# A change to a kernel

A Trainium2 kernel in raw Bass. Each change is traced through the code before it is run; then its result is given, and at the end why.

## The inputs

From the reference program:

~~~python
D_MODEL = 1024
BATCH = 1
SEQ = 256
DEPTH = 4
N_MIXERS = 3
EPS = 1e-6
D_FF = -(-8 * D_MODEL // (3 * 256)) * 256
FOURIER_GROUP = 128
N_FOURIER_GROUPS = D_MODEL // FOURIER_GROUP
S5_GROUP = 16
S5_GROUPS = D_MODEL // S5_GROUP
S5_STATE = 64
S5_DT_MIN = 1e-3
S5_DT_MAX = 1e-1
HEAD_DIM = 64
HEADS_PER_GROUP = D_MODEL // HEAD_DIM
DILATED_GROUPS = ((128, 1), (512, 4), (2048, 16))
N_ATTN_GROUPS = len(DILATED_GROUPS)
N_ATTN_HEADS = N_ATTN_GROUPS * HEADS_PER_GROUP
QKV_WIDTH = N_ATTN_GROUPS * 3 * HEADS_PER_GROUP * HEAD_DIM
ATTN_OUT = HEADS_PER_GROUP * HEAD_DIM
NUM_BUCKETS = 32
MAX_DISTANCE = 1024
N_LAYERS_A = (DEPTH + 2) // 3
N_LAYERS_B = (DEPTH + 1) // 3
N_LAYERS_C = DEPTH // 3
DEPTH_2 = 2
SSD_HEADS = 16
SSD_HEAD_DIM = 64
D_SSD = SSD_HEADS * SSD_HEAD_DIM
SSD_GROUPS = 2
SSD_STATE = 128
SSD_CONV = 4
SSD_CHUNK = 256
CONV_DIM = D_SSD + 2 * SSD_GROUPS * SSD_STATE
ATT_HEADS = 8
ATT_HEAD_DIM = 128
D_ATT = ATT_HEADS * ATT_HEAD_DIM
IDX_HEADS = 8
def setup_inputs(seed=0):
    out = dict(first_inputs(seed))
    for name, value in second_inputs(seed + 1).items():
        if name != "x":
            out[name + "_2"] = value
    return out
def setup_inputs(seed=0):
    import zlib
    import numpy as np
    out = dict(_drawn_inputs(seed))
    spreads = {}
    factors = {'s5_lambda_re': 34.821,
     'attn_q_gain': 4.033,
     'attn_k_gain': 4.183,
     'norm_ffn1_2': 5.644,
     'norm_mix_2': 2.824,
     'conv_b_2': 11.276,
     'ssd_norm_2': 19.682,
     'norm_ffn2_2': 7.997,
     'final_norm_2': 8.055,
     'd_skip_2': 8.0}
    for name, (base, spread) in spreads.items():
        noise = np.random.default_rng([zlib.crc32(name.encode()), seed]).standard_normal(out[name].shape)
        drawn = base * np.exp(spread * noise) if base else spread * noise
        out[name] = jnp.asarray(drawn.astype(out[name].dtype))
    for name, factor in factors.items():
        out[name] = (out[name] * factor).astype(out[name].dtype)
    return out
~~~

## The kernel

This version passes the check below. Parts that the changes do not touch are left out, as marked.

~~~python
import itertools
from contextlib import ExitStack
import numpy as np
import concourse.bass as bass
from concourse import mybir
from concourse.alu_op_type import AluOpType as ALU
F32 = mybir.dt.float32
F32R = mybir.dt.float32r
ACT = mybir.ActivationFunctionType
AX = mybir.AxisListType
P = 128
D = 1024
S = 256
# ... lines 14 to 28 left out
HEADS = 16
E = 64
GROUPS = ((128, 1), (512, 4), (2048, 16))
NG = len(GROUPS)
BUCKETS = 32
MAX_DISTANCE = 1024
HB = 4
SSD_H = 16
SSD_P = 64
SSD_G = 2
# ... lines 39 to 45 left out
ROPE_D = P // 4
# ... lines 47 to 95 left out
def build(nc, A, out, stop=None):
# ... lines 97 to 99 left out
    for n, (st, after) in enumerate(zip(stages, stages[1:] + [{}])):
# ... lines 101 to 103 left out
    with ExitStack() as ctx:
        def sb(name, shape, dt=F32):
            return ctx.enter_context(nc.sbuf_tensor(name, shape, dt))
        def sem(name):
            return ctx.enter_context(nc.semaphore(name))
# ... lines 109 to 116 left out
        eps = sb("eps", [P, 1])
# ... lines 118 to 126 left out
        ident = sb("ident", [P, P])
# ... lines 128 to 130 left out
        bank = [psum[:, i, :] for i in range(8)]
# ... lines 132 to 190 left out
        e_loaded = sem("e_loaded")
        e_made = sem("e_made")
        e_stored = sem("e_stored")
        qk_sq_ready = sem("qk_sq_ready")
# ... lines 195 to 200 stand in the diff
        bias_loaded = [sem(f"bias_loaded{i}") for i in range(3)]
        sc_ready = sem("sc_ready")
        sc_biased = sem("sc_biased")
        max_ready = sem("max_ready")
# ... lines 205 to 209 left out
        pt_copied = sem("pt_copied")
        o_ready = sem("o_ready")
        o_copied = sem("o_copied")
# ... lines 213 to 283 left out
        NC = 8
# ... lines 285 to 287 left out
            def take(cls, n):
                cls.at += n
                return arena[:, cls.at - n:cls.at]
# ... lines 291 to 338 left out
        def s5_table(r, ahead, d, f):
            c0 = f * NC + d * NC // 2
            cols = slice(c0, c0 + NC // 2)
            if d == 0:
                tab = s5.pow[:, r, ahead:ahead + S5_T, cols]
            else:
                tab = s5.pow[:, r, S5_T - 1 + ahead:(ahead - 1 if ahead else None):-1, cols]
            return tab.rearrange("p k c -> p c k").unsqueeze(3).to_broadcast([P, NC // 2, S5_T, S5_P])
        def s5_over_rows(v, d, f):
            c0 = f * NC + d * NC // 2
            return v[:, c0:c0 + NC // 2, :].unsqueeze(2).to_broadcast([P, NC // 2, S5_T, S5_P])
        def s5_part(v, d):
            return v[:, d * NC // 2:(d + 1) * NC // 2, :].rearrange("p c (k m) -> p c k m", k=S5_T)
        assert all(d % 2 == 0 for _, d in GROUPS[1:]) and GROUPS[0][1] == 1
        UNITS = 2 * HB
# ... lines 354 to 361 stand in the diff
                return []
            more = PANELS - UNITS
            p = (hb + 1) * PANELS
            return list(range(p, p + more + 1)) if s == 0 else [p + more + s]
        def da_panel(p):
            hb, i = divmod(p, PANELS)
            return hb, i, hb * QK + i if i < QK else hb * NG + i - QK
        class da:
            at = 0
            @classmethod
            def take(cls, n):
                cls.at += n
                return arena[:, cls.at - n:cls.at]
# ... lines 375 to 381 stand in the diff
        da.bias = da.take(3 * NG * S).rearrange("p (b g k) -> p b g k", b=3, g=NG)
        da.pair_ones = da.take(P)
        da.gain = da.take(2 * NG)
        n_units = HEADS * 2
        da.stat = da.take(4 * n_units).rearrange("p (r u) -> p r u", r=4)
        e_at, e_w = 9 * S, 2 * S
        da.rel = arena[0:BUCKETS, e_at:e_at + NG * HEADS]
        e_at += NG * HEADS
        da.onehot = arena[0:BUCKETS, e_at:e_at + e_w]
        da.mask = arena[0:NG * HEADS, e_at + e_w:e_at + 2 * e_w]
        da.e = arena[0:NG * HEADS, e_at + 2 * e_w:e_at + 3 * e_w]
        assert e_at + 3 * e_w <= 4096
        e_dram = nc.dram_tensor("bias_by_distance", (NG * HEADS, 2 * S), F32, kind="Internal").ap()
# ... lines 395 to 398 left out
            def take(cls, n):
                cls.at += n
                assert cls.at <= arena.shape[1], cls.at
                return arena[:, cls.at - n:cls.at]
# ... lines 403 to 415 left out
        mx.col = mx.take(CONV_T * (CONV + 1) + KT + KT + 3)
        mx.convw = mx.col[:, 0:CONV_T * CONV].rearrange("p (c k) -> p c k", c=CONV_T)
# ... lines 418 to 439 left out
        mx.at = qi_at
# ... lines 441 to 444 left out
        mx.at = raw_at
        mx.yatt = mx.take(KT * S).rearrange("p (c s) -> p c s", c=KT)
        mx.pt = mx.take(2 * S).rearrange("p (b s) -> p b s", b=2)
# ... lines 448 to 454 left out
        RELUS = 8
# ... lines 456 to 472 left out
        def _(sp):
            sp.dma_start(x[:, :, :], A["x"].rearrange("(c p) t -> p c t", p=P)).then_inc(x_loaded, 16)
            sp.dma_start(gains[:, :], A["gains"]).then_inc(const_loaded, 16)
            sp.dma_start(ident[:, :], A["ident"]).then_inc(const_loaded, 16)
            sp.dma_start(s5.par, A["s5_lam"].rearrange("p (r c) -> p r c", r=3)).then_inc(const_loaded, 16)
            for n in range(SLOTS):
                sp.dma_start(raw[:, n, :], A["panels"][n]).then_inc(panel_loaded[n], 16)
# ... lines 480 to 484 left out
            def panel_rounds(first, count):
                with sp.Fori(0, count) as i:
                    for k in range(SLOTS):
                        sp.wait_ge(lo_ready, i * SLOTS + first * SLOTS + k + 1)
                        sp.dma_start(raw[:, k, :], A["panels"][bass.ds(i * SLOTS + (SLOTS + first * SLOTS + k), 1), :, :]
                                     .rearrange("o p n -> p (o n)")).then_inc(panel_loaded[k], 16)
            if any(st["kind"] == "s5" for st in stages):
# ... lines 492 to 494 left out
                for n in range(s5_n0 + 2, s5_n0 + 5):
# ... lines 496 to 502 left out
                    sp.dma_start(raw[:, n % SLOTS, :], A["panels"][n]).then_inc(panel_loaded[n % SLOTS], 16)
# ... lines 504 to 506 left out
            for n in range(SLOTS * (rounds + 1), n_panels + 1):
                sp.wait_ge(lo_ready, n - SLOTS + 1)
                sp.dma_start(raw[:, n % SLOTS, :], A["panels"][n]).then_inc(panel_loaded[n % SLOTS], 16)
# ... lines 510 to 520 left out
        def _(pool):
            pool.memset(ones[:, :], 1.0).then_inc(const_set, 1)
            pool.memset(eps[:, :], EPS).then_inc(const_set, 1)
            pool.memset(eps_head[:, :], E * EPS).then_inc(const_set, 1)
# ... lines 525 to 530 left out
            def dilated_mixer(st):
                pool.wait_ge(x_ready, st["xr"])
                pool.dma_start(da.pair_ones, A["pair_ones"]).then_inc(e_loaded, 16)
                pool.dma_start(da.gain, A["qk_gain"]).then_inc(e_loaded, 16)
                if mixes:
# ... lines 536 to 542 stand in the diff
                    pool.dma_start(da.bias[:, u % 3], src).then_inc(bias_loaded[u % 3], 16)
                if mixes:
                    rope_cosines()
            n_prep = 0
            def then(*ins):
                nonlocal n_prep
                for q in ins:
# ... lines 550 to 552 left out
            def s5_prepare():
# ... lines 554 to 575 left out
                for k in (1, 2, 4):
                    f0, f1 = (p[:, r, k].unsqueeze(1).to_broadcast([P, k, S5_G]) for r in range(2))
# ... lines 578 to 624 left out
            def mix_loads(st):
                pool.wait_ge(x_ready, st["xr"])
                i = st["i"]
                pool.dma_start(mx.col, A["mix_col"][i]).then_inc(mix_loaded, 16)
# ... lines 629 to 634 left out
            def turn_heads(st):
# ... lines 636 to 639 left out
                for r in range(KT):
# ... lines 641 to 645 left out
                    for half in range(2):
                        rows = [slice(m * ROPE_D // 2, (m + 1) * ROPE_D // 2) for m in (half, 1 - half)]
                        pool.dma_start(swap[rows[0]], part[rows[1]]).then_inc(halves_swapped, 16)
# ... lines 649 to 655 left out
            def s5_mixer(st):
# ... lines 657 to 665 left out
                for n, f in enumerate(W_POOL):
                    if n:
                        pool.wait_ge(s5_wp_ready, n)
                    for d in range(2):
# ... lines 670 to 679 left out
                        ins = pool.tensor_tensor(w_im, w_im, tmp[:, 1], ALU.subtract)
# ... lines 681 to 697 left out
        def _(a):
# ... lines 699 to 712 left out
            def norm(st):
                n = st["norm"]
                a.wait_ge(x_loaded, 16)
                if st["late"]:
# ... lines 717 to 719 left out
                    for b in range(4):
# ... lines 721 to 723 left out
                        for c in (2 * b, 2 * b + 1):
                            ins = a.activation(h_hi[:, c], x[:, c], ACT.Copy, scale=gains[:, n * KT + c:n * KT + c + 1])
# ... lines 726 to 798 left out
            def s5_mixer(st):
                def factors(f):
                    if f == 1:
                        a.wait_ge(lo_ready, st["n0"] + 2)
                    for q in range(4):
                        n = s5_use("T", f) + q
                        a.wait_ge(s5_fill, n + 1)
                        a.activation(s5.win[f % 2][:, 4 * q:4 * q + 4, :], s5_bank(n)[:, :].rearrange(
                            "p (m q) -> p m q", m=4), ACT.Copy).then_inc(s5_evac, 1)
                def lags(f):
                    n = s5_use("K", f)
                    a.wait_ge(s5_fill, n + 1)
                    a.activation(s5.kc, s5_bank(n)[:, 0:LAGS * S5_P], ACT.Copy).then_inc(s5_evac, 1)
                def toeplitz(f):
                    for q in range(2):
                        n = s5_use("C", f) + q
                        a.wait_ge(s5_fill, n + 1)
                        a.activation(s5.tc[:, :, 4 * q:4 * q + 4, :].rearrange("p g i m -> p i g m"), s5_bank(n)[:, :].rearrange(
                            "p (i g m) -> p i g m", i=4, g=KT), ACT.Copy).then_inc(s5_evac, 1)
                def inputs(f):
                    n = s5_use("I", f)
                    a.wait_ge(s5_fill, n + 1)
                    a.activation(s5.z[:, :, f * NC:(f + 1) * NC, :], s5_bank(n)[:, :].rearrange(
                        "p (r c k) -> p r c k", r=2, c=NC), ACT.Copy).then_inc(s5_evac, 1)
# ... lines 823 to 829 left out
                for b in (0, 2):
                    a.activation(s5.u[:, b].rearrange("p g f c -> p (g f c)"), bank[b][:, :], ACT.Copy).then_inc(s5_u_copied, 1)
# ... lines 832 to 838 left out
                for b in range(2):
                    a.activation(s5.zbd[:, b].rearrange("p r c n -> p (r c) n"), zeros[:, 0:2 * S5_C].bitcast(F32).unsqueeze(
                        1).to_broadcast([P, 2 * NC, 2 * S5_C]), ACT.Copy).then_inc(s5_zeroed, 1)
                for f in range(KT):
                    a.activation(h[:, f], h[:, f], ACT.Copy, scale=s5.d[:, f:f + 1]).then_inc(s5_hd_ready, 1)
# ... lines 844 to 846 left out
                for n, f in enumerate(W_ORDER):
                    if n >= 2:
                        a.wait_ge(s5_out_ready, n - 1)
                    for d in range(2):
                        for e in range(2):
# ... lines 852 to 854 left out
                            a.activation(s5.zbd[half, n % 2, :, 4 * d:4 * d + 4, at:at + S5_C - 1],
                                         z[:, :, :, 0:S5_C - 1] if d == 0 else z[:, :, :, S5_C - 2::-1],
                                         ACT.Copy).then_inc(s5_spread, 1)
                for b in range(4):
# ... lines 859 to 861 left out
                    a.activation(h_hi[:, 2 * b:2 * b + 2, :], h[:, 2 * b:2 * b + 2, :], ACT.Copy).then_inc(s5_g_hi_ready, 1)
# ... lines 863 to 870 left out
            def dilated_mixer(st):
                n0 = st["n0"]
                def evacuate(p):
                    hb, i, c = da_panel(p)
                    b = bank[p % 3]
                    a.wait_ge(panel_done, n0 + p + 1)
                    if i < QK:
                        if c >= 2:
                            a.wait_ge(qk_ss_ready, c - 1)
                        a.activation(da.sq[:, c % 2], b[:, :], ACT.Square).then_inc(qk_sq_ready, 1)
                        if hb >= 2:
                            a.wait_ge(sc_ready, UNITS * (hb - 1))
                        g, which = i // 2, i % 2
                        a.activation(da.qk[:, hb % 2, which, g], b[:, :].rearrange("p (m n) -> p m n", m=2), ACT.Copy,
                                     scale=da.gain[:, which * NG + g:which * NG + g + 1]).then_inc(qk_copied, 1)
                    else:
                        if hb >= 2:
                            a.wait_ge(o_ready, UNITS * (hb - 1))
                        a.activation(da.v[:, hb % 2, i - QK], b[:, :].rearrange("p (m n) -> p m n", m=2),
                                     ACT.Copy).then_inc(v_copied, 1)
                    if i % 2 == 0 and 2 <= i <= QK:
                        c, g = hb * QK + i - 2, i // 2 - 1
# ... lines 893 to 903 stand in the diff
                    a.activation(da.sc[:, u % 3], da.sc[:, u % 3], ACT.Exp, bias=da.stat[:, 1, u:u + 1],
                                 accum_out=da.stat[:, 2, u:u + 1]).then_inc(p_ready, 1)
                def copy_p(u):
                    a.wait_ge(pt_ready, u + 1)
                    if u >= 2:
# ... lines 909 to 918 stand in the diff
                a.wait_ge(e_loaded, 16 * 5)
                for p in range(PANELS):
                    split(n0 + p + 2)
                    evacuate(p)
                last = n_units - UNITS
                for u in range(last):
                    panels = da_panels(u)
                    if u:
                        copy_p(u - 1)
                    split(n0 + panels[0] + 2)
                    exp(u)
                    evacuate(panels[0])
# ... lines 931 to 951 stand in the diff
                for p in range(37, 40):
                    split(n0 + p + 2)
            def rope_sines():
# ... lines 955 to 960 left out
            def mixer(st):
# ... lines 962 to 968 left out
                def keep(dst, p, func=ACT.Copy):
# ... lines 970 to 974 left out
                def relus(us):
                    for u in us:
# ... lines 977 to 981 left out
                        a.activation(mx.relu[:, u % RELUS, 0:keys], bank[4 + u % 4][:, 0:keys], ACT.Relu,
                                     scale=E ** -0.5).then_inc(relu_ready, 1)
                def copy_xt(qs):
                    for q in qs:
                        a.wait_ge(xt_ready, 4 * i + q + 1)
                        a.activation(mx.xt[:, :, q * 2 * P:(q + 1) * 2 * P], bank[5 + q % 2][:, :].rearrange(
                            "p (t n) -> p t n", t=2), ACT.Copy).then_inc(xt_copied, 1)
# ... lines 989 to 993 left out
                def copy_p(u):
                    n, keys = units * i + u, (u % 2 + 1) * P
                    a.wait_ge(att_pt_ready, n + 1)
                    if u >= 2:
                        a.wait_ge(att_o_ready, n - 1)
                    a.activation(mx.pt[:, u % 2, 0:keys], bank[6][:, 0:keys], ACT.Copy).then_inc(att_pt_copied, 1)
                def copy_o(u):
                    head, qt = u // 2, u % 2
                    a.wait_ge(att_o_ready, units * i + u + 1)
                    a.activation(mx.yatt[:, head, qt * P:(qt + 1) * P], bank[7][:, u % 2 * P:(u % 2 + 1) * P],
                                 ACT.Copy).then_inc(att_o_copied, 1)
                def upper_ssd(bs):
                    for b in bs:
                        a.wait_ge(y_normed, 4 * i + b + 1)
                        a.activation(out_pair((h_hi, act_hi), False, b), mx.y[:, 2 * b:2 * b + 2, :],
                                     ACT.Copy).then_inc(y_hi_ready, 1)
                def upper_att(bs):
                    for b in bs:
                        a.wait_ge(att_o_copied, units * i + 4 * (b + 1))
                        a.activation(out_pair((h_hi, act_hi), True, b), mx.yatt[:, 2 * b:2 * b + 2, :],
                                     ACT.Copy).then_inc(att_hi_ready, 1)
# ... lines 1015 to 1021 left out
                a.activation(mx.dt[0], b[0:SSD_H, S:2 * S], ACT.Copy).then_inc(mix_copied, 1)
# ... lines 1023 to 1027 left out
                for p in range(XBC, Q):
# ... lines 1029 to 1034 left out
                    if p == XBC:
                        a.wait_ge(tok_ready, i + 1)
                        a.activation(mx.tok, bank[7][:, 0:2 * P].rearrange("p (t n) -> p t n", t=2), ACT.Copy).then_inc(tok_copied, 1)
                        a.activation(pick_head, ident[0:SSD_H, 0:SSD_H], ACT.Copy)
                        a.activation(cs_hi, mx.small[0:SSD_H, :], ACT.Copy).then_inc(cs_hi_ready, 1)
# ... lines 1040 to 1069 left out
                for p in range(Z + 3, OUT_ATT):
# ... lines 1071 to 1078 left out
                    if p == V + 1:
                        a.wait_ge(yss_ready, i + 1)
                        a.activation(mx.rms, bank[(Z + 2) % PROJ_BANKS][:, :].rearrange("p (g s) -> p g s", g=2), ACT.Sqrt,
                                     bias=eps[:, 0:1], scale=SSD_G / D).then_inc(yrms_ready, 1)
# ... lines 1083 to 1118 left out
        def _(v):
# ... lines 1120 to 1126 left out
            def late_lo(st, b):
                n = st["norm"]
                v.wait_ge(h_hi_ready, 4 * st["hs"] + b + 1)
                for c in (2 * b, 2 * b + 1):
                    ins = v.scalar_tensor_tensor(h_lo[:, c], x[:, c], gains[:, n * KT + c:n * KT + c + 1],
                                                 h_hi[:, c].bitcast(F32), ALU.mult, ALU.subtract)
                ins.then_inc(h_lo_ready, 1)
            def norm(st):
# ... lines 1135 to 1150 left out
                for b in range(5):
                    if b < 4:
                        for c in (2 * b, 2 * b + 1):
                            ins = v.scalar_tensor_tensor(h[:, c, :], x[:, c, :], gains[:, n * KT + c:n * KT + c + 1],
# ... lines 1155 to 1253 left out
            def s5_product(out_, m, k, f, ahead, sem_part, sem_done, n):
                if n:
                    v.wait_ge(sem_done, n)
                for d in range(2):
# ... lines 1258 to 1272 left out
                    ins = v.tensor_tensor(im, im, tmp[:, 1], ALU.add if k > 0 else ALU.subtract)
                    ins.then_inc(sem_part if d == 0 else sem_done, 1)
# ... lines 1275 to 1290 left out
            def s5_mixer(st):
# ... lines 1292 to 1315 left out
                for k in range(1, S5_C - 1):
# ... lines 1317 to 1322 left out
                    ins = v.tensor_tensor(z1, z1, m2, ALU.add)
                    ins.then_inc(s5_step, 1)
# ... lines 1325 to 1334 left out
                for half in range(2):
                    if half:
                        copy_y(2)
                    tiles = slice(4 * half, 4 * half + 4)
# ... lines 1339 to 1362 left out
            def dilated_mixer(st):
                n0 = st["n0"]
                def scale_due(p):
                    hb, i, _ = da_panel(p)
# ... lines 1367 to 1388 stand in the diff
                    for g, tile in enumerate(tiles):
                        cols = slice(at, at + tile.shape[1] * P)
                        at = cols.stop
                        ins = v.scalar_tensor_tensor(da.sc[:, u % 3, cols].rearrange("p (z j) -> p z j", j=P),
                                                     da_bank(u)[:, cols].rearrange("p (z j) -> p z j", j=P),
                                                     da.rq[:, hb % 2, g, m, qt, e:e + 1], tile, ALU.mult, ALU.add)
                    ins.then_inc(sc_biased, 1)
                    v.wait_ge(sc_biased, u + 1)
# ... lines 1397 to 1400 left out
                def scale_p(u):
                    v.wait_ge(p_ready, u + 1)
                    v.reciprocal(da.stat[:, 3, u:u + 1], da.stat[:, 2, u:u + 1]).then_inc(rden_ready, 1)
                    v.wait_ge(rden_ready, u + 1)
                    v.tensor_scalar(da.sc[:, u % 3], da.sc[:, u % 3], da.stat[:, 3, u:u + 1], None,
                                    ALU.mult).then_inc(p_scaled, 1)
                def lower(b):
                    v.wait_ge(o_hi_ready, b + 1)
# ... lines 1409 to 1424 stand in the diff
                split(n0 + 38)
                for u in range(last + 1, n_units + 1):
                    if u < n_units:
                        bias(u)
                    scale_p(u - 1)
                    if u - last <= BLOCKS - 1:
                        lower(u - last - 1)
                lower(BLOCKS - 1)
# ... lines 1433 to 1436 left out
            def mixer(st):
                nonlocal n_steps
                i, n0 = st["i"], st["n0"]
                def then(*ins):
                    nonlocal n_steps
                    for q in ins:
# ... lines 1443 to 1471 left out
                def add_scores(us):
                    for u in us:
# ... lines 1474 to 1477 left out
                        if hd == 0:
                            v.wait_ge(mix_step, n_steps)
                            ins = ts(sco, mx.relu[:, u % RELUS, 0:keys], mx.wi[:, qt, hd:hd + 1], None, ALU.mult)
                        else:
                            v.wait_ge(idx_added, n)
                            ins = stt(sco, mx.relu[:, u % RELUS, 0:keys], mx.wi[:, qt, hd:hd + 1], sco, ALU.mult, ALU.add)
                        ins.then_inc(idx_added, 1)
# ... lines 1485 to 1648 left out
        def _(t):
# ... lines 1650 to 1742 left out
            def s5_mixer(st):
                half = [slice(0, S5_N), slice(S5_N, P)]
                def take(n):
                    if n == 3:
                        t.wait_ge(rms_ready, st["hn"] + 1)
                    if n >= 4:
                        t.wait_ge(s5_evac, n - 3)
                    return s5_bank(n)
                def factors(f):
                    t.wait_ge(s5_v_ready, f + 1)
                    for q in range(4):
                        to = take(s5_use("T", f) + q)
# ... lines 1755 to 1758 left out
                def lags(f):
                    to = take(s5_use("K", f))
                    t.wait_ge(s5_cbd_loaded[f % 2], 16 * (f // 2 + 1))
                    for d in (1, 0):
                        at = 0 if d else (S5_T - 1) * S5_P
                        for r in range(2):
                            for pair in range(4):
                                rows = slice(pair * 2 * S5_P, (pair + 1) * 2 * S5_P)
# ... lines 1767 to 1771 left out
                def toeplitz(f):
                    t.wait_ge(s5_evac, s5_use("K", f) + 1)
                    for q in range(2):
                        to = take(s5_use("C", f) + q)
# ... lines 1776 to 1779 left out
                def inputs(f):
                    t.wait_ge(s5_evac, s5_use("T", f) + 4)
                    to = take(s5_use("I", f))
# ... lines 1783 to 1796 left out
                def rows_of_u():
                    for g in range(2):
                        for k in range(2):
                            for b in range(4):
                                rows = slice(b * 32, (b + 1) * 32)
# ... lines 1802 to 1822 left out
                def channels_of_y(v):
                    t.wait_ge(s5_y_copied, 2 * v + 2)
                    for k in range(2):
                        for g in range(2):
                            for tb in range(4):
                                rows = slice(tb * 32, (tb + 1) * 32)
                                for b in range(4):
                                    at = k * S + v * P
                                    last = t.matmul(bank[4 + tb][b * 32:(b + 1) * 32, at:at + P],
                                                    s5.pick[rows, k, (1 - g) * S5_P:(3 - g) * S5_P],
                                                    s5.y[rows, 4 * v:4 * v + 4, 2 * b + g, :],
# ... lines 1834 to 1864 left out
                    for k in range(KT):
                        last = mm3(o[:, m * COLS:(m + 1) * COLS], (h_hi[:, k, tokens[m]], h_lo[:, k, tokens[m]]),
                                   weights(n, k * COLS, COLS), k == 0, k == KT - 1)
                last.then_inc(panel_done, 1)
            def dilated_mixer(st):
                n0 = st["n0"]
                alone = n_units - UNITS
                def sums(c):
# ... lines 1873 to 1887 stand in the diff
                        _, i3, c3 = da_panel(p - 3)
                        t.wait_ge(qk_copied if i3 < QK else v_copied, c3 + 1)
                    o = bank[p % 3]
                    if i < QK:
                        project(n0 + p, 0, o=o, parts=None if p else (h_lo_ready, 4 * st["hs"]))
                    else:
# ... lines 1894 to 1912 stand in the diff
                        t.wait_ge(pt_copied, u)
                    for i in range(4):
# ... lines 1915 to 1931 stand in the diff
                    for c in tiles:
                        for m in range(2):
                            last = mm3(bank[k][:, m * S:(m + 1) * S], weights(n0 + 36 + k, c * COLS + m * P),
                                       (h_hi[:, c], h_lo[:, c]), c + m == 0, c == KT - 1)
                        if k == 3 and c in (1, 3, 5):
                            last.then_inc(h_free, 1)
                    if tiles[-1] == KT - 1:
                        last.then_inc(panel_done, 1)
                t.wait_ge(rms_ready, st["hn"] + 1)
                t.wait_ge(e_loaded, 16 * 5)
# ... lines 1942 to 1966 stand in the diff
            def mixer(st):
                i, n0 = st["i"], st["n0"]
                units = 2 * ATT_H
                def arrive(p):
                    if p >= PROJ_BANKS:
                        t.wait_ge(mix_copied, OUT_SSD * i + p - PROJ_BANKS + 1)
                    if p >= V:
                        project_tokens(n0 + p, bank[p % PROJ_BANKS], (slice(0, P), slice(P, S)))
# ... lines 1975 to 1989 left out
                def sums(j):
                    for e in range(2):
                        n = SSD_H * i + 2 * j + e
                        if j:
                            t.wait_ge(decay_arg, n - 1)
                        head = pick_head[:, 2 * j + e:2 * j + e + 1].to_broadcast([SSD_H, P])
                        t.matmul(bank[4 + e][:, 0:S], head, cs_hi, start=True, stop=False)
                        t.matmul(bank[4 + e][:, 0:S], head, cs_lo, start=False, stop=True).then_inc(cs_ready, 1)
# ... lines 1998 to 2009 left out
                def scores(u):
                    hd, qt = divmod(u, 2)
                    t.wait_ge(heads_turned, KT * i + 4 + hd // 2 + 1)
                    if u >= 2:
                        t.wait_ge(att_biased, units * i + u - 1)
                    t.matmul(bank[4 + u % 2][:, 0:(qt + 1) * P], mx.q[:, hd, qt * P:(qt + 1) * P],
                             mx.k[:, hd, 0:(qt + 1) * P], start=True, stop=True).then_inc(att_sc_ready, 1)
# ... lines 2017 to 2024 left out
                def out_(u):
                    hd, qt = divmod(u, 2)
                    t.wait_ge(mix_copied, OUT_SSD * i + V + hd // 2 + 1)
                    t.wait_ge(att_pt_copied, units * i + u + 1)
                    if u:
                        t.wait_ge(att_o_copied, units * i + u)
                    for k in range(qt + 1):
                        last = t.matmul(bank[7][:, u % 2 * P:(u % 2 + 1) * P], mx.v[:, k, hd * P:(hd + 1) * P],
                                        mx.pt[:, u % 2, k * P:(k + 1) * P], start=(k == 0), stop=(k == qt))
                    last.then_inc(att_o_ready, 1)
# ... lines 2035 to 2043 left out
                for p in range(XBC + 1, Q):
# ... lines 2045 to 2048 left out
                    for u in range(4 * (p - Q + 4), 4 * (p - Q + 5)) if p >= Q - 4 else ():
                        qt, hd = divmod(u, IDX_H)
                        rows = slice(hd % 2 * E, hd % 2 * E + E)
                        if u >= 4:
                            t.wait_ge(relu_ready, 2 * IDX_H * i + u - 3)
                        t.matmul(bank[4 + u % 4][:, 0:(qt + 1) * P], mx.qi[rows, hd // 2, qt * P:(qt + 1) * P],
                                 mx.ki[rows, 0:(qt + 1) * P], start=True, stop=True).then_inc(idx_ready, 1)
# ... lines 2056 to 2146 left out
def lay_out(inp):
    x = np.asarray(inp["x"])[0]
    a = {"x": np.ascontiguousarray(x.T)}
    panels = []
    rows = []
# ... lines 2152 to 2165 left out
    cols = []
# ... lines 2167 to 2251 left out
def kernel(**inputs):
    import concourse.bacc as bacc
    from concourse.bass_utils import run_bass_kernel_spmd
    data, panels = lay_out({name: np.asarray(value) for name, value in inputs.items()})
# ... lines 2256 to 2264 left out
~~~

## The check

Each version is built for the chip and then run in the instruction-level simulator with its race detector on. The run must end, and the outputs must be finite and agree with the reference within bounds. A version can fail by a data race, a semaphore race, a deadlock, NaN or inf, wrong values, a read of memory that it has not written, or a refusal by the build. The simulator fills memory that was never written with NaN and refuses most reads of bytes that still belong to an earlier tile. The race detector takes semaphore waits and drains, with what follows from them, as order. Queue order serves between TensorE's matmuls and transposes, except in the row-tile case below; on another engine it does not order a compute instruction's write after an earlier compute instruction's read, whatever the distance. It also counts as data races, when nothing orders them, two engines on one PSUM bank and 32-partition quadrant, reads included; two matmuls from different row tiles of one tiling mode into one bank and quadrant; and two Pool instructions in which different Q7 cores both read or both write the same 16 partitions, the cores being counted from each operand's start partition. A wait on an engine's compute instruction covers its earlier compute instructions. Most reads of SBUF or PSUM bytes last written under another tensor's name are refused, padding included.

## Change 1, to the kernel above

~~~diff
--- before.py
+++ after.py
@@ -195,6 +195,7 @@
         qk_ss_ready = sem("qk_ss_ready")
         qk_rms_ready = sem("qk_rms_ready")
         qk_rstd_ready = sem("qk_rstd_ready")
+        qk_wide_ready = sem("qk_wide_ready")
         qk_copied = sem("qk_copied")
         qk_ready = sem("qk_ready")
         v_copied = sem("v_copied")
@@ -354,8 +355,11 @@
         QK = 2 * NG
         PANELS = 3 * NG
         BLOCKS = HEADS // HB
+        def da_unit(u):
+            hb, m, qt, e = u // UNITS, u // 4 % 2, u // 2 % 2, u % 2
+            return hb, hb * HB + 2 * m + e, m, e, qt
         def da_bank(u):
-            return bank[3] if u >= (BLOCKS - 1) * UNITS and u % 2 else bank[4]
+            return bank[3 if u % 2 else 4]
         def da_panels(u):
             hb, s = divmod(u, UNITS)
             if hb + 1 == BLOCKS:
@@ -375,7 +379,8 @@
         da.qk = da.take(2 * 2 * NG * 2 * S).rearrange("p (b w g m s) -> p b w g m s", b=2, w=2, g=NG, m=2)
         da.v = da.take(2 * NG * 2 * S).rearrange("p (b g m s) -> p b g m s", b=2, g=NG, m=2)
         da.sq = da.take(2 * 2 * S).rearrange("p (b n) -> p b n", b=2)
-        da.rs = da.take(2 * 2 * S).rearrange("p (b n) -> p b n", b=2)
+        da.rk = da.take(2 * UNITS).rearrange("p (b n) -> p b n", b=2)
+        da.take(2 * 2 * S - 2 * UNITS)
         da.rq = da.take(2 * NG * UNITS).rearrange("p (b g m t e) -> p b g m t e", b=2, g=NG, m=2, t=2)
         da.sc = da.take(3 * 2 * S).rearrange("p (b n) -> p b n", b=3)
         da.pt = da.take(2 * 2 * S).rearrange("p (b n) -> p b n", b=2)
@@ -536,7 +541,7 @@
                     rope_angles()
                 pool.wait_ge(e_stored, 16)
                 for u in range(n_units):
-                    head, qt = u // 2, u % 2
+                    _, head, _, _, qt = da_unit(u)
                     if u >= 3:
                         pool.wait_ge(sc_biased, u - 2)
                     src = bass.AP(e_dram.tensor, head * 2 * S + qt, [[2, P], [HEADS * 2 * S, NG], [1, S]])
@@ -893,11 +898,11 @@
                         a.wait_ge(qk_ss_ready, c + 2)
                         if hb >= 2:
                             a.wait_ge(sc_biased, UNITS * (hb - 1))
-                        a.activation(da.rq[:, hb % 2, g].rearrange("p m t e -> p (m t e)"), bank[3][:, 0:UNITS], ACT.Sqrt,
+                        a.activation(da.rq[:, hb % 2, g].rearrange("p m t e -> p (m t e)"), bank[7][:, S:S + UNITS], ACT.Sqrt,
                                      bias=eps_head[:, 0:1]).then_inc(qk_rms_ready, 1)
                         if c >= 4:
                             a.wait_ge(qk_ready, c - 2)
-                        a.activation(da.rs[:, c // 2 % 2], bank[5][:, :], ACT.Sqrt, bias=eps[:, 0:1],
+                        a.activation(da.rk[:, c // 2 % 2], bank[7][:, S + UNITS:S + 2 * UNITS], ACT.Sqrt, bias=eps[:, 0:1],
                                      scale=1.0 / E).then_inc(qk_rms_ready, 1)
                 def exp(u):
                     a.wait_ge(neg_ready, u + 1)
@@ -909,10 +914,9 @@
                         a.wait_ge(o_ready, u - 1)
                     a.activation(da.pt[:, u % 2], bank[6][:, :], ACT.Copy).then_inc(pt_copied, 1)
                 def copy_o(u):
-                    head, qt = u // 2, u % 2
-                    rows = slice(head % 2 * E, head % 2 * E + E)
-                    a.wait_ge(o_ready, u + 1)
-                    a.activation(h[rows, head // 2, qt::2], bank[7][rows, 0:P], ACT.Copy).then_inc(o_copied, 1)
+                    _, head, _, _, qt = da_unit(u)
+                    a.wait_ge(o_ready, u + 2)
+                    a.activation(h[:, head // 2, qt::2], bank[7][:, 0:P], ACT.Copy).then_inc(o_copied, 2)
                 def upper(b):
                     a.wait_ge(o_copied, UNITS * (b + 1))
                     a.activation(h_hi[:, 2 * b:2 * b + 2, :], h[:, 2 * b:2 * b + 2, :], ACT.Copy).then_inc(o_hi_ready, 1)
@@ -931,21 +935,21 @@
                     for p in panels[1:]:
                         split(n0 + p + 2)
                         evacuate(p)
-                    if u:
-                        copy_o(u - 1)
+                    if u and u % 2 == 0:
+                        copy_o(u - 2)
                 copy_p(last - 1)
                 split(n0 + 38)
                 exp(last)
-                copy_o(last - 1)
+                copy_o(last - 2)
                 for b in range(BLOCKS - 1):
                     upper(b)
-                for u in range(last + 1, n_units + 2):
+                for u in range(last + 1, n_units + 1):
                     if u < n_units:
                         exp(u)
-                    if u - 1 < n_units:
-                        copy_p(u - 1)
-                    if u - 2 >= last:
-                        copy_o(u - 2)
+                    copy_p(u - 1)
+                    if u - 3 >= last and (u - 3) % 2 == 0:
+                        copy_o(u - 3)
+                copy_o(n_units - 2)
                 upper(BLOCKS - 1)
                 if mixes:
                     rope_sines()
@@ -1367,22 +1371,30 @@
                     if i % 2 == 0 or not 3 <= i <= QK + 1:
                         return
                     g, c = (i - 3) // 2, hb * QK + i - 3
-                    rq, rs, k = da.rq[:, hb % 2, g], da.rs[:, c // 2 % 2], da.qk[:, hb % 2, 1, g]
+                    rq, rk = da.rq[:, hb % 2, g], da.rk[:, c // 2 % 2]
                     v.wait_ge(qk_rms_ready, c + 2)
                     v.reciprocal(rq, rq).then_inc(qk_ready, 1)
-                    v.reciprocal(rs, rs).then_inc(qk_rstd_ready, 1)
-                    v.wait_ge(qk_rstd_ready, c // 2 + 1)
+                    v.reciprocal(rk, rk).then_inc(qk_rstd_ready, 1)
+                def scale_k(p):
+                    hb, i, _ = da_panel(p)
+                    if i % 2 or not 4 <= i <= QK + 2:
+                        return
+                    g, c = (i - 4) // 2, hb * QK + i - 4
+                    k = da.qk[:, hb % 2, 1, g].rearrange("p m (j z) -> p m z j", z=2)
+                    v.wait_ge(qk_wide_ready, c // 2 + 1)
                     v.wait_ge(qk_copied, c + 2)
-                    v.tensor_tensor(k, k, rs.rearrange("p (m n) -> p m n", m=2), ALU.mult).then_inc(qk_ready, 1)
+                    for m in range(2):
+                        ins = v.tensor_tensor(k[:, m], k[:, m], bank[5][:, m * S:(m + 1) * S].rearrange(
+                            "p (z j) -> p z j", z=2), ALU.mult)
+                    ins.then_inc(qk_ready, 1)
                 def bias(u):
-                    qt = u % 2
+                    hb, _, m, e, qt = da_unit(u)
                     v.wait_ge(sc_ready, u + 1)
                     v.wait_ge(bias_loaded[u % 3], 16 * (u // 3 + 1))
                     if u >= 3:
                         v.wait_ge(pt_ready, u - 2)
                     if u % UNITS == 0:
                         v.wait_ge(qk_ready, QK * (u // UNITS + 1))
-                    hb, m, e = u // UNITS, u // 4 % 2, u // 2 % 2
                     tiles = [da.bias[:, u % 3, 0, ::-1].rearrange("p (j z) -> p z j", z=2)]
                     tiles += [da.bias[:, u % 3, g:g + 1, S - 1 - qt::-2] for g in range(1, NG)]
                     at = 0
@@ -1409,16 +1421,19 @@
                     v.tensor_tensor(h_lo[:, 2 * b:2 * b + 2, :], h[:, 2 * b:2 * b + 2, :],
                                     h_hi[:, 2 * b:2 * b + 2, :].bitcast(F32), ALU.subtract).then_inc(o_lo_ready, 1)
                 for p in range(PANELS):
+                    scale_k(p)
                     split(n0 + p + 2)
                     scale_due(p)
                 last = n_units - UNITS
                 for u in range(last):
+                    panels = da_panels(u)
+                    scale_k(panels[0])
                     bias(u)
-                    panels = da_panels(u)
                     split(n0 + panels[0] + 2)
                     scale_p(u)
                     scale_due(panels[0])
                     for p in panels[1:]:
+                        scale_k(p)
                         split(n0 + p + 2)
                         scale_due(p)
                 bias(last)
@@ -1873,15 +1888,27 @@
                     t.wait_ge(qk_sq_ready, c + 1)
                     if c >= 2:
                         t.wait_ge(qk_rms_ready, c - 1)
-                    if c % 2 == 0:
-                        for m in range(2):
-                            for qt in range(2):
-                                at = (2 * m + qt) * 2
-                                last = t.matmul(bank[3][:, at:at + 2], da.sq[:, 0, m * S + qt:(m + 1) * S:2],
+                    for m in range(2):
+                        for qt in range(2):
+                            at = S + c % 2 * UNITS + (2 * m + qt) * 2
+                            for up in range(2):
+                                first = m * S + qt + up * P
+                                last = t.matmul(bank[7][up * E:(up + 1) * E, at:at + 2], da.sq[:, c % 2, first:first + P:2],
                                                 da.pair_ones[:, 0:P:E], start=True, stop=True)
-                    else:
-                        last = t.matmul(bank[5][:, :], da.pair_ones, da.sq[:, 1], start=True, stop=True)
                     last.then_inc(qk_ss_ready, 1)
+                def widen(c):
+                    t.wait_ge(qk_rstd_ready, c // 2 + 1)
+                    if c >= 2:
+                        t.wait_ge(qk_ready, c)
+                    for m in range(2):
+                        for qt in range(2):
+                            at = m * S + qt * P
+                            for e in range(2):
+                                col = (2 * m + qt) * 2 + e
+                                last = t.matmul(bank[5][e * E:(e + 1) * E, at:at + P],
+                                                da.rk[:, c // 2 % 2, col:col + 1].to_broadcast([P, E]), ident[:, :],
+                                                start=True, stop=True)
+                    last.then_inc(qk_wide_ready, 1)
                 def panel(p):
                     hb, i, _ = da_panel(p)
                     if p >= 3:
@@ -1894,19 +1921,23 @@
                         project_tokens(n0 + p, o, (slice(0, S, 2), slice(1, S, 2)))
                     if 1 <= i <= QK:
                         sums(hb * QK + i - 1)
+                    if i % 2 and 3 <= i <= QK + 1:
+                        widen(hb * QK + i - 3)
                 def scores(u):
-                    hb, head, qt = u // UNITS, u // 2, u % 2
-                    m, rows = head // 2 % 2, slice(head % 2 * E, head % 2 * E + E)
+                    hb, _, m, _, qt = da_unit(u)
                     t.wait_ge(qk_ready, QK * (hb + 1))
                     if u:
-                        t.wait_ge(sc_biased, u if u <= alone + 1 else u - 1)
-                    q, k = da.qk[rows, hb % 2, 0, :, m], da.qk[rows, hb % 2, 1, :, m]
-                    t.matmul(da_bank(u)[:, 0:S].rearrange("p (z j) -> p z j", z=2), q[:, 0, qt::2],
-                             k[:, 0, :].rearrange("p (j z) -> p z j", z=2), start=True, stop=True)
-                    for g in range(1, NG):
-                        last = t.matmul(da_bank(u)[:, S + (g - 1) * P:S + g * P], q[:, g, qt::2], k[:, g, qt::2],
-                                        start=True, stop=True)
-                    last.then_inc(sc_ready, 1)
+                        t.wait_ge(sc_biased, u)
+                    for g in range(NG):
+                        for e in range(2):
+                            rows = slice(e * E, e * E + E)
+                            q, k = da.qk[rows, hb % 2, 0, g, m], da.qk[rows, hb % 2, 1, g, m]
+                            to = da_bank(u + e)[:, S + (g - 1) * P:S + g * P] if g else \
+                                da_bank(u + e)[:, 0:S].rearrange("p (z j) -> p z j", z=2)
+                            last = t.matmul(to, q[:, qt::2], k[:, qt::2] if g else k.rearrange("p (j z) -> p z j", z=2),
+                                            start=True, stop=True)
+                            if g == NG - 1:
+                                last.then_inc(sc_ready, 1)
                 def values(u):
                     t.wait_ge(p_scaled, u + 1)
                     if u:
@@ -1915,17 +1946,18 @@
                         last = t.transpose(bank[6][:, i * P:(i + 1) * P], da.sc[:, u % 3, i * P:(i + 1) * P], ident[:, :])
                     last.then_inc(pt_ready, 1)
                 def out_(u):
-                    hb, head, qt = u // UNITS, u // 2, u % 2
-                    rows = slice(head % 2 * E, head % 2 * E + E)
-                    cols = slice(head % HB * E, head % HB * E + E)
-                    t.wait_ge(pt_copied, u + 1)
+                    hb, _, m, _, qt = da_unit(u)
+                    t.wait_ge(pt_copied, u + 2)
                     t.wait_ge(v_copied, NG * (hb + 1))
                     if u:
                         t.wait_ge(o_copied, u)
                     for i, (g, parity) in enumerate(((0, 0), (0, 1), (1, qt), (2, qt))):
-                        last = t.matmul(bank[7][rows, 0:P], da.v[:, hb % 2, g, parity, cols],
-                                        da.pt[:, u % 2, i * P:(i + 1) * P], start=(i == 0), stop=(i == 3))
-                    last.then_inc(o_ready, 1)
+                        for e in range(2):
+                            rows, cols = slice(e * E, e * E + E), slice((2 * m + e) * E, (2 * m + e + 1) * E)
+                            last = t.matmul(bank[7][rows, 0:P], da.v[:, hb % 2, g, parity, cols],
+                                            da.pt[:, (u + e) % 2, i * P:(i + 1) * P], start=(i == 0), stop=(i == 3))
+                            if i == 3:
+                                last.then_inc(o_ready, 1)
                 def output(k, tiles):
                     t.wait_ge(lo_ready, n0 + 36 + k + 1)
                     t.wait_ge(o_lo_ready, (tiles[-1] + 2) // 2)
@@ -1942,25 +1974,24 @@
                 for p in range(PANELS):
                     panel(p)
                 for u in range(alone):
-                    scores(u)
+                    if u % 2 == 0:
+                        scores(u)
                     for p in da_panels(u):
                         panel(p)
-                    if u:
-                        out_(u - 1)
+                    if u and u % 2 == 0:
+                        out_(u - 2)
                     values(u)
                 scores(alone)
-                out_(alone - 1)
-                scores(alone + 1)
                 early = list(range(KT - 2))
                 for u in range(alone, n_units):
-                    if u + 2 < n_units:
-                        scores(u + 2)
+                    if u % 2 == 0:
+                        out_(u - 2)
+                        if u + 2 < n_units:
+                            scores(u + 2)
+                    elif u > alone + 1:
+                        output((u - alone) // 2 - 1, early)
                     values(u)
-                    if u > alone:
-                        out_(u - 1)
-                    if u - alone in (2, 4, 6):
-                        output((u - alone) // 2 - 1, early)
-                out_(n_units - 1)
+                out_(n_units - 2)
                 for k in range(3):
                     output(k, [KT - 2, KT - 1])
                 output(3, early + [KT - 2, KT - 1])
~~~

### Trace

1. The hunks, in order.
   - New semaphore `qk_wide_ready`.
   - `da_unit` renumbers units to (hb, m, qt, e). `da_bank` gives bank 3 to odd units and bank 4 to even ones.
   - `da.rs` becomes `da.rk` (16 columns) plus a filler of 2·512−16, so the arena total is unchanged.
   - Pool bias loads take the head from `da_unit`.
   - ACT `evacuate`: both Sqrts now read bank 7, columns 256:264 and 264:272. They read banks 3 and 5 before.
   - ACT `copy_o` handles a pair of units over 128 partitions, increments by 2, and its call sites move.
   - DVE: `scale_k` reads bank 5; `bias` uses the new indices; the loops call `scale_k`.
   - PE: `sums` writes bank 7, the new `widen` writes bank 5, `scores` and `out_` work in pairs, and the loops are reordered.

2. Semaphore and unit numbering. `da_unit(0..7)` gives (m,qt,e) = 000, 001, 010, 011, then m=1. Head is hb·4+2m+e, so 32 units cover 16 heads by 2 parities. The `rq` index `[.., m, qt, e]` agrees with `sums` column (2m+qt)·2+e. No unit is missed.

3. Arena bytes. `rk` takes 2·8 = 16 columns and the filler 1024−16, equal to the old 2·2·256. Nothing after it moves. `rk` is written by the Sqrt before the reciprocal and `widen` read it.

4. Pair scheduling, suspected deadlock. PE `out_(0)` runs at u=2 and waits `pt_copied` 2. ACT at u=2 runs `copy_p(1)`, which waits `pt_ready` 2 from `values(1)`, already issued. `out_(2)` waits `o_copied` 2, supplied by `copy_o(0)` at ACT u=2. `copy_p(3)` waits `o_ready` 2, which `out_(0)` gives. In the tail, `scores(26)` waits `sc_biased` 26, given by `bias(25)`, whose scores came with `scores(24)`. `out_(30)` waits `pt_copied` 32 from the final `copy_p(31)`, and `copy_o(30)` waits `o_ready` 32. No cycle appears.

5. `scores` pairs. The e=0 matmul reads rows 0:64 and writes bank 4; e=1 reads rows 64:128 and writes bank 3. Different row tiles therefore have different banks. `wait_ge(sc_biased, u)` covers both earlier readers. `out_` uses column tiles, with output rows 0:64 and 64:128, contracting over 128, so no row-tile clash arises.

6. `widen` counts. For c=2 it waits `qk_rstd_ready` 2 and `qk_ready` 2. DVE increments `qk_ready` at panel 3 (rq), panel 4 (`scale_k`) and panel 5 (rq). The value 2 is therefore reached by the `scale_k` that read bank 5. Bank 5 closes. The matmul is `rk` broadcast times identity, which turns per-token columns into rows. The token order also matches: rk partition j is token 2j+qt, and `scale_k` views k as z then j.

7. `sums` shapes. `first = m*256 + qt + up*128`, step 2, gives 64 columns. For m=1, qt=1, up=1 the slice is 385:513:2 on a width of 512. Clipped, it names 385..511, still 64 elements. Whether the builder clips or objects is not shown, so this is only a residual doubt.

8. Bank 7 between `sums` and the Sqrts, first block. Is the next `sums` held until both Sqrts have read?
   - ACT `evacuate(2)` has c=0. It issues Square with `qk_sq_ready` to 3, the copy of qk, then Sqrt to `rq` from `bank[7][:, S:S + UNITS]` with `qk_rms_ready` to 1, then Sqrt to `rk` from `bank[7][:, S + UNITS:S + 2 * UNITS]` with `qk_rms_ready` to 2.
   - PE `panel(3)` calls `sums(2)`. It waits `qk_sq_ready` ≥ 3 and, by `t.wait_ge(qk_rms_ready, c - 1)`, `qk_rms_ready` ≥ 1. It then writes bank 7 columns 256:264 on all partitions.
   - The value 1 is the first Sqrt alone. The second may still be reading bank 7.

9. Does some other wait of PE cover the second Sqrt? The wait in `panel(3)` is on `qk_copied` for panel 0. The weights of panel 3 were split by ACT and DVE ahead of this `evacuate`, since each loop trip splits n0+p+2. DVE first waits for rms count 2 in `scale_due(3)`, after splitting n0+5, which panel 3 does not need. `widen(0)` needs that reciprocal, but it follows `sums(2)` on PE. Nothing orders the two. In the old code this count sufficed: `sums(2)` wrote bank 3, read by the first Sqrt, and `sums(3)` with count 2 wrote bank 5. The merge into one bank broke the match. The Trainium skill's PSUM page says a TensorE write and a ScalarE read of one bank and quadrant collide even at disjoint columns.

10. A middle trip repeats it. `sums(4)` waits rms 3, while the Sqrt that makes 4 reads bank 7. So does every even c ≥ 2.

11. Bank 7 between `copy_o` and `sums`. At u=2 ACT runs `evacuate(12)` (i=3), then `copy_o(0)` reading bank 7 columns 0:128. At u=3 PE runs `panel(13)` (i=4), hence `sums(9)`. It waits `qk_sq_ready` 10, the Square inside `evacuate(12)`, and `qk_rms_ready` 8, an earlier Sqrt. Both precede `copy_o(0)` on ACT. `values(2)` in between waits on `exp(2)`, also earlier. The write into bank 7 is unordered with this read too.

12. Weighing. Units, spaces, pair counts and bank 5 close; the slice end at 513 stays a small doubt about a refusal. The unordered bank 7 pair in step 8 exists on every schedule, from panel 3 of the dilated mixer, and step 11 adds another. The forecast is a data race through a PSUM bank conflict.

Verdict before the run: it fails with a data race (chance of passing: 5 in 100).

### Result

The version was refused by the build.

~~~text
IndexError: slice (Some(385), Some(513), Some(2)) for dimension 2 is out of range [0, 512] for [128, 2, 512]
  line 2156, in _: todo[st["kind"]](st)
  line 1975, in dilated_mixer: panel(p)
  line 1923, in panel: sums(hb * QK + i - 1)
  line 1896, in sums: last = t.matmul(bank[7][up * E:(up + 1) * E, at:at + 2], da.sq[:, c % 2, first:first + P:2],
~~~

## Trying a fix

Step 7's doubt is the refusal: `sums` slices `da.sq` as 385:513:2 on width 512, so the stop must be `first + P - 1`. Steps 8 and 11 found the races hidden behind it: `sums` needs both Sqrts of the earlier pair and any outstanding `copy_o` finished before rewriting bank 7.

~~~diff
--- before.py
+++ after.py
@@ -1888,5 +1888,5 @@
                     t.wait_ge(qk_sq_ready, c + 1)
                     if c >= 2:
-                        t.wait_ge(qk_rms_ready, c - 1)
+                        t.wait_ge(qk_rms_ready, c // 2 * 2)
                     for m in range(2):
                         for qt in range(2):
@@ -1894,5 +1894,5 @@
                             for up in range(2):
                                 first = m * S + qt + up * P
-                                last = t.matmul(bank[7][up * E:(up + 1) * E, at:at + 2], da.sq[:, c % 2, first:first + P:2],
+                                last = t.matmul(bank[7][up * E:(up + 1) * E, at:at + 2], da.sq[:, c % 2, first:first + P - 1:2],
                                                 da.pair_ones[:, 0:P:E], start=True, stop=True)
                     last.then_inc(qk_ss_ready, 1)
@@ -1977,4 +1977,6 @@
                     if u % 2 == 0:
                         scores(u)
+                    if u > 2:
+                        t.wait_ge(o_copied, (u - 1) // 2 * 2)
                     for p in da_panels(u):
                         panel(p)
~~~

The slice 385:512:2 still names 64 tokens. An even `c` now waits for both Sqrts of the pair before, and each trip waits for every `copy_o` whose `out_` is already issued; both come from earlier ACT work, so no cycle appears. `out_` falls in even trips and the Sqrts in odd ones, so `pt_copied` covers them. The main risk is an earlier user of bank 7 or 5 in left-out lines, or another builder refusal. Chance of passing: 77 in 100.

The patched version passed the check.

The run confirms that this build accepts the stop `first + P - 1` and that all the hunks together pass; nothing was run on a chip. No run tested the two waits alone. The patch cures the refusal and keeps the whole change. The `o_copied` wait also holds projections that no `sums` follows, as in trip 7; inside `sums` it would be narrower.

## Why change 1 failed

The rule comes from the message: the builder checks the stop as written against the width, not the last element that the step names. The check fires while the kernel is traced, before any schedule, bank or semaphore is examined. The removed code was protected because its slice ended at `(m + 1) * S`, which is at most the width.

On a chip. The build refuses this version, so no program exists and nothing reaches a chip.

The trace in hindsight. The forecast was wrong at steps 7 and 12. Step 7 formed the slice that is refused, then left it as "only a residual doubt". Step 12 ranked it below a race, although a build refusal precedes any run. A printed stop beyond a printed width deserved first place.

Step 10 is also too wide with "So does every even c ≥ 2". `sums(6)` waits for `qk_sq_ready` 7, the Square in `evacuate(9)`, which follows both Sqrts of `evacuate(6)` on ACT; a wait on an engine's compute instruction covers its earlier compute instructions. So c = 6, 12 and 18 close, while c = 2 and 4 do not.

The bank 7 faults of steps 8 and 11 hold on paper, but no run showed them: the first version was refused, and the patched version carries waits against both. The race detector found no race in the patched version.

To carry over. When a change splits a strided slice into pieces with an explicit stop, compute the stop for the largest index and offset: this builder refuses a stop past the dimension even when the last element named lies inside. Rank such a refusal ahead of any race.
